# A change to a kernel

A Trainium2 kernel in Tile. Each change is traced through the code before it is run; then its result is given, and at the end why.

## The inputs

From the reference program:

~~~python
D_MODEL = 2048
BATCH = 1
SEQ = 256
DEPTH = 1
N_META = 16
HEAD_DIM = 64
RWKV_HEADS = 16
RWKV_WIDTH = RWKV_HEADS * HEAD_DIM
FOX_HEADS = 16
FOX_WIDTH = FOX_HEADS * HEAD_DIM
DECAY_LORA = 96
AAA_LORA = 96
GATE_LORA = 256
D_FF = -(-8 * D_MODEL // (3 * 256)) * 256
Q_BLOCK = 128
RMS_EPS = 1e-6
GN_EPS = 64e-5
ATTN_SCALE = HEAD_DIM ** -0.5
RWKV_SPLITS = (RWKV_WIDTH, 2 * RWKV_WIDTH, 3 * RWKV_WIDTH,
               3 * RWKV_WIDTH + DECAY_LORA, 3 * RWKV_WIDTH + DECAY_LORA + AAA_LORA)
RWKV_COLS = 3 * RWKV_WIDTH + DECAY_LORA + AAA_LORA + GATE_LORA
FOX_SPLITS = (FOX_WIDTH, 2 * FOX_WIDTH, 3 * FOX_WIDTH)
FOX_COLS = 3 * FOX_WIDTH + FOX_HEADS
N_IN = RWKV_COLS + FOX_COLS + 2 * D_MODEL
kernel_name = 'hybrid_rwkv7_fox_meta_gated_block'
F32 = jnp.float32
_drawn_inputs = setup_inputs
def setup_inputs(seed: int = 0) -> dict:
    key = jax.random.key(seed)
    ks = jax.random.split(key, 24)
    nrm = lambda k, shape, scale: jax.random.normal(k, shape, F32) * scale
    Dp = DEPTH
    return {
        'x': nrm(ks[0], (BATCH, SEQ, D_MODEL), 1.0),
        'meta_tokens': nrm(ks[1], (N_META, D_MODEL), 1.0),
        'norm1_g': 1.0 + nrm(ks[2], (Dp, D_MODEL), 0.05),
        'w_in': nrm(ks[3], (Dp, D_MODEL, N_IN), D_MODEL ** -0.5),
        'rwkv_mu': jax.random.uniform(ks[4], (Dp, RWKV_COLS), F32, 0.0, 1.0),
        'rwkv_w0': jax.random.uniform(ks[5], (Dp, RWKV_WIDTH), F32, -5.0, -1.0),
        'rwkv_w2': nrm(ks[6], (Dp, DECAY_LORA, RWKV_WIDTH), 0.5 * DECAY_LORA ** -0.5),
        'rwkv_a0': nrm(ks[7], (Dp, RWKV_WIDTH), 0.1),
        'rwkv_a2': nrm(ks[8], (Dp, AAA_LORA, RWKV_WIDTH), 0.5 * AAA_LORA ** -0.5),
        'rwkv_g2': nrm(ks[9], (Dp, GATE_LORA, RWKV_WIDTH), GATE_LORA ** -0.5),
        'rwkv_k_k': 0.85 + nrm(ks[10], (Dp, RWKV_WIDTH), 0.05),
        'rwkv_k_a': 1.0 + nrm(ks[11], (Dp, RWKV_WIDTH), 0.05),
        'rwkv_r_k': nrm(ks[12], (Dp, RWKV_HEADS, HEAD_DIM), 0.1),
        'rwkv_gn_w': 1.0 + nrm(ks[13], (Dp, RWKV_WIDTH), 0.05),
        'rwkv_gn_b': nrm(ks[14], (Dp, RWKV_WIDTH), 0.01),
        'fox_q_norm_g': 1.0 + nrm(ks[15], (Dp, HEAD_DIM), 0.05),
        'fox_k_norm_g': 1.0 + nrm(ks[16], (Dp, HEAD_DIM), 0.05),
        'fox_f_bias': jax.random.uniform(ks[17], (Dp, FOX_HEADS), F32, 1.0, 4.0),
        'w_branch_a': nrm(ks[18], (Dp, RWKV_WIDTH, D_MODEL), RWKV_WIDTH ** -0.5),
        'w_branch_b': nrm(ks[19], (Dp, FOX_WIDTH, D_MODEL), FOX_WIDTH ** -0.5),
        'w_o': nrm(ks[20], (Dp, D_MODEL, D_MODEL), D_MODEL ** -0.5),
        'norm2_g': 1.0 + nrm(ks[21], (Dp, D_MODEL), 0.05),
        'w_gate_up': nrm(ks[22], (Dp, D_MODEL, 2 * D_FF), D_MODEL ** -0.5),
        'w_down': nrm(ks[23], (Dp, D_FF, D_MODEL), D_FF ** -0.5),
    }
def setup_inputs(seed=0):
    import zlib
    import numpy as np
    out = dict(_drawn_inputs(seed))
    spreads = {}
    factors = {'rwkv_w2': 6.449,
     'rwkv_a0': 4.238,
     'rwkv_k_k': 21.54,
     'rwkv_k_a': 3.464,
     'rwkv_gn_w': 3.502,
     'rwkv_gn_b': 28.693,
     'fox_q_norm_g': 7.979,
     'fox_k_norm_g': 5.95}
    for name, (base, spread) in spreads.items():
        noise = np.random.default_rng([zlib.crc32(name.encode()), seed]).standard_normal(out[name].shape)
        drawn = base * np.exp(spread * noise) if base else spread * noise
        out[name] = __import__('jax').numpy.asarray(drawn.astype(out[name].dtype))
    for name, factor in factors.items():
        out[name] = (out[name] * factor).astype(out[name].dtype)
    return out
~~~

## The kernel

This version passes the check below. Parts that the changes do not touch are left out, as marked.

~~~python
import math
from contextlib import ExitStack
import concourse.bass as bass
import concourse.tile as tile
from concourse import mybir
from concourse._compat import with_exitstack
from concourse.masks import make_identity
F32 = mybir.dt.float32
F32R = mybir.dt.float32r
I32 = mybir.dt.int32
AF = mybir.ActivationFunctionType
ALU = mybir.AluOpType
# ... lines 13 to 15 left out
P = 128
D = 2048
NMETA = 16
T = 256
L = NMETA + T
HD = 64
MR = HD + NMETA
W = 1024
DFF = 5632
RMS_EPS = 1e-6
GN_EPS = 64e-5
KAPPA = math.exp(-0.5)
NEG = -1.0e30
R1, R2 = 0.703952253, 2.38924456
ROOT = 0.375 * R1
KT = D // P
C_FOX = 3520
C_FL = 6592
C_GATE = 6608
COLS = {}
NCOL = 0
for _n, _k in (("n1", 16), ("mu", 24), ("mu_w", 1), ("mu_a", 1), ("mu_g", 2), ("w0", 8), ("a0", 8), ("k_k", 8),
               ("k_a", 8), ("r_k", 8), ("gn_w", 8), ("gn_b", 8), ("q_g", 1), ("k_g", 1), ("n2", 16)):
    COLS[_n] = NCOL
    NCOL += _k
NLO = 464
RAWB = 4
WB = 4
ZB = 6
MB = 4
EB = 8
GATEB = 3
PSM = 4
WCOLS = 4 * L
PLACE = (0, 16, 24)
APART = (1, 32, 32)
PLACE_T = (8, 16)
# ... lines 53 to 64 stand in the diff
LANE = 24000
GAP = 250
HOLD = 3500
LERP = 2800
BIAS = 30000
STEP = 1000
NORM = 6500
SUMS = 3500
X_V = 1900
X_SC = 1600
X_EXP = 1100
X_DIV = 2600
X_PT = 2000
X_PT0 = 4400
Y_SQ = 1400
N_SUM = 2000
N_FIRST = 1800
N_ROOT = 3600
Y_KK = 2900
Y_DECAY = 1400
Y_AB = 6000
Y_MAT = 2900
Y_NEXT = 5200
Y_BONUS = 1200
Y_TRBK = 1400
Y_TRV = 1100
Y_TR0 = 1600
Y_RHS = 1400
Y_U = 1400
Y_XT = 1400
Y_QT = 1200
Y_GN = 1400
FORGET = 14000
SCALES = 2500
@with_exitstack
def hybrid_block(ctx, tc, A, out, dbg=None):
# ... lines 101 to 107 left out
    cp = ctx.enter_context(tc.tile_pool(name="cp", bufs=1))
    wp = ctx.enter_context(tc.tile_pool(name="wp", bufs=1))
    psm = ctx.enter_context(tc.tile_pool(name="psm", bufs=PSM, space=PSUM))
    psa = ctx.enter_context(tc.tile_pool(name="psa", bufs=8 - PSM, space=PSUM))
    dp = ctx.enter_context(tc.tile_pool(name="dp", bufs=1, space=DRAM))
# ... lines 113 to 126 left out
    for h in range(2):
        rows = slice(h * HD, (h + 1) * HD)
        nc.gpsimd.memset(bsum[rows, h:h + 1], 1.0)
        nc.gpsimd.memset(mup[rows, :], 1.0)
        for i, op in enumerate((ALU.is_gt, ALU.is_ge)):
            v = mup[rows, i * HD:(i + 1) * HD]
            nc.gpsimd.affine_select(out=v, in_=v, compare_op=op, fill=0.0, base=0,
                                    pattern=[[1, HD]], channel_multiplier=-1)
    for h in range(2):
        nc.gpsimd.tensor_copy(bones[:, h * HD:(h + 1) * HD], bsum[:, h:h + 1].to_broadcast([P, HD]))
# ... lines 137 to 149 left out
    nc.gpsimd.tensor_copy(allones, ones.to_broadcast([P, P]))
    xp_pool = tc.tile_pool(name="xp", bufs=1, reuse_waits="tile")
    xp = xp_pool.__enter__()
    xhl = xp.tile([P, KT, 2, L], F32R, tag="xhl", name="xhl")
# ... lines 154 to 156 left out
    lo_pool = tc.tile_pool(name="lo", bufs=1, reuse_waits="tile")
    lo = lo_pool.__enter__()
    y_pool = tc.tile_pool(name="yp", bufs=1, side="right", reuse_waits="tile")
    yp = y_pool.__enter__()
    ya = yp.tile([P, 8, T], F32, tag="ya", name="ya")
    yb = yp.tile([P, 8, T], F32, tag="yb", name="yb")
    fx_pool = tc.tile_pool(name="fx", bufs=1, side="right", reuse_waits="tile")
    fx = fx_pool.__enter__()
    rw_pool = tc.tile_pool(name="rw", bufs=1, side="right", reuse_waits="tile")
    rw = rw_pool.__enter__()
# ... lines 167 to 191 left out
    raw0 = wp.tile([P, 1024], F32, tag="raw", name="raw", bufs=RAWB)
# ... lines 193 to 203 left out
    def xsplit(i, m):
# ... lines 205 to 207 left out
        nc.vector.scalar_tensor_tensor(xl[:, k, :], src, sc, xh[:, k, :].bitcast(F32),
                                       op0=ALU.mult, op1=ALU.subtract)
    def squares(i):
        if i == 0:
            for m, src in enumerate((x0[:, :L], xs[0][:, 1, :])):
# ... lines 213 to 215 left out
        nc.vector.tensor_tensor(xsum, xsum, xs[i], op=ALU.add)
    def rsqrt_steps(pool, y, x, shape, tag):
        t = shape if pool is None else pool.tile(shape, F32, tag=tag, name=tag)
        nc.vector.tensor_scalar(y.bitcast(I32), x.bitcast(I32), -0.5, 1595932665.0, op0=ALU.mult, op1=ALU.add)
        nc.vector.tensor_tensor(t, y, y, op=ALU.mult)
        nc.vector.scalar_tensor_tensor(t, x, -1.0, t, op0=ALU.mult, op1=ALU.mult)
        nc.vector.scalar_tensor_tensor(y, t, R2, y, op0=ALU.add, op1=ALU.mult)
# ... lines 223 to 225 left out
        nc.vector.scalar_tensor_tensor(t, t, 10.0 / 3.0, t, op0=ALU.add, op1=ALU.mult)
        nc.vector.tensor_scalar(t, t, ROOT, 5.0 * ROOT, op0=ALU.mult, op1=ALU.add)
        nc.vector.tensor_tensor(y, t, y, op=ALU.mult)
        yield STEP
    def rsqrt_small(*args):
        for _ in rsqrt_steps(*args):
            pass
    def rstd1():
        parts = [et(f"{n}1").bitcast(F32R) for n in ("xqh", "xql")]
        split(*parts, xsum)
        def back():
# ... lines 237 to 240 left out
            nc.vector.tensor_scalar(ms, ps, 1.0 / D, RMS_EPS, op0=ALU.mult, op1=ALU.add)
# ... lines 242 to 246 left out
    order.__enter__()
# ... lines 248 to 252 left out
    def wload(parts, n, between=None, lay=None):
        raw = wp.tile([P, 1024], F32, tag="raw", name="raw", bufs=RAWB)
        wh = wp.tile([P, WCOLS], F32R, tag="wh", name="wh", bufs=WB)
        wl = wp.tile([P, WCOLS], F32R, tag="wl", name="wl", bufs=WB)
        if lay is not None:
            (_, _, shape, ((_, src),)), = parts
            odd, *first = lay
            nc.sync.dma_start(raw.rearrange("p (k c) -> p k c", c=shape[1]), src)
            if odd is None:
                rr = raw.rearrange("p (r c) -> p r c", c=T)
                th, tl = (t.rearrange("p (r c) -> p r c", c=L)[:, :, s:s + T] for t, s in zip((wh, wl), first))
            else:
                rr = raw.rearrange("p (j q c) -> p q j c", q=2, c=shape[1])
                th, tl = ((t if odd else t[:, s:s + 1024]).rearrange("p (q e) -> p q e", q=2)
                          [:, :, odd and s:(odd and s) + 512].rearrange("p q (j c) -> p q j c", c=shape[1])
                          for t, s in zip((wh, wl), first))
            nc.scalar.activation(th, rr, AF.Copy)
            nc.vector.tensor_tensor(tl, rr, th.bitcast(F32), op=ALU.subtract)
            return [(th, tl)]
        res = []
        for prow, c0, shape, srcs in parts:
# ... lines 274 to 277 left out
            kw = {f"d{i}": d for i, d in enumerate(shape)}
            def v(t):
                return t[:prow, c0:c0 + size].rearrange(f"p ({names}) -> p {names}", **kw)
            for sel, src in srcs:
                nc.sync.dma_start(v(raw)[sel], src)
            if between is not None:
                between(len(res))
            cs_ = slice(c0, c0 + size)
            nc.scalar.activation(wh[:prow, cs_], raw[:prow, cs_], AF.Copy)
            nc.vector.tensor_tensor(wl[:prow, cs_], raw[:prow, cs_], wh[:prow, cs_].bitcast(F32), op=ALU.subtract)
# ... lines 288 to 292 left out
    def mm3(ps, wh, wl, ah, al, first, last):
        nc.tensor.matmul(ps, wh, ah, start=first, stop=False)
        nc.tensor.matmul(ps, wh, al, start=False, stop=False)
        nc.tensor.matmul(ps, wl, ah, start=False, stop=last)
# ... lines 297 to 301 left out
    def stage(st):
        try:
            step = next(st[1]) or HOP
# ... lines 305 to 307 left out
        step, st[2] = step if isinstance(step, tuple) else (step, None)
        st[0] = clock[0] + step
# ... lines 310 to 315 left out
    def slot(ns):
# ... lines 317 to 320 left out
        group = []
        for st in due:
            if st[2] and st[2][0] == "fox":
# ... lines 324 to 326 left out
                group = [c for c in mate if c[0] <= clock[0]] + [st]
            else:
                group = [st]
                if st[2]:
                    group += [c for c in due if c[2] and c[2][0] == "fox" and st[2][1] + c[2][1] <= 8 - PSM][:1]
            break
        if group:
            clock[2] = 0.0
            for st in group:
                stage(st)
            clock[1] = clock[0] + max(GAP, MIX * clock[2])
    def finish_job():
        if pending:
            pending.pop()()
    def run(jobs):
        for load, mul in jobs:
            w = load()
            finish_job()
            pending.append(lambda w=w, mul=mul: mul(w))
    def drain():
        finish_job()
        while streams:
            stage(min(streams, key=lambda st: st[0]))
    def mm2(ps, wh, wl, act, first, last):
        if last:
            nc.tensor.matmul(ps[:, :T], wl, act[:, 0, :], start=False, stop=False)
        nc.tensor.matmul(ps.rearrange("p (a t) -> p a t", a=2), wh, act, start=first, stop=last)
        if not last:
            nc.tensor.matmul(ps[:, :T], wl, act[:, 0, :], start=False, stop=False)
    def halves(dst, ps):
        nc.scalar.activation(dst, ps[:, :T], AF.Copy)
        nc.vector.tensor_tensor(dst, dst, ps[:, T:], op=ALU.add)
    def cm_jobs(wap, nk, act, n0, n, post, alloc=main_ps, name="cm", two=True, lay=PLACE):
        box = []
        cols = wap.shape[1]
        nm, kb = cols // P, 1024 // cols
        def mk(q):
            def load():
                return wload([(P, 0, [kb, cols], [((ALL,), kblock(wap[q * kb * P:(q + 1) * kb * P, :]))])], 1024,
                             lay=lay)
            def mul(w):
                (wh, wl), = w
                if q == 0:
                    box.extend(alloc(f"{name}_{m}") for m in range(nm))
                for m in range(nm):
                    ms = slice(m * P, (m + 1) * P)
                    for k in range(kb):
                        kt = q * kb + k
                        a = act[:, kt, :, n0:n0 + n]
                        if n == T and two:
                            mm2(box[m], wh[:, k % 2, k // 2, ms], wl[:, k % 2, k // 2, ms], a, kt == 0, kt == nk - 1)
                        else:
                            mm3(box[m][:, :n], wh[:, k % 2, k // 2, ms], wl[:, k % 2, k // 2, ms], a[:, 0], a[:, 1],
                                kt == 0, kt == nk - 1)
                        slot(3 * n / 2.4)
                if q == nk // kb - 1:
                    post(box)
            return load, mul
        return [mk(q) for q in range(nk // kb)]
    def lerp(ps, rows, mucol, dst, full, later=None):
        z = zt_("z")
        d = zt_("zd")
        if full:
            nc.gpsimd.memset(z[:rows, 0:1], 0.0)
            nc.vector.tensor_tensor(z[:rows, 1:1 + L], ps[:rows, :L], rsb[:rows], op=ALU.mult)
            pr, cu, n = z[:rows, 0:L], z[:rows, 1:1 + L], L
        else:
            nc.vector.tensor_tensor(z[:rows, 0:T + 2], ps[:rows, :T + 2], rsb[:rows, NMETA - 2:], op=ALU.mult)
            pr, cu, n = z[:rows, 1:T + 1], z[:rows, 2:T + 2], T
        if later is None:
            nc.vector.tensor_tensor(d[:rows, :n], pr, cu, op=ALU.subtract)
        else:
            nc.gpsimd.tensor_tensor(d[:rows, :n], pr, cu, op=ALU.subtract)
        def finish():
            nc.vector.scalar_tensor_tensor(dst, d[:rows, :n], mucol, cu, op0=ALU.mult, op1=ALU.add)
            if later is not None:
# ... lines 403 to 405 left out
        if later is None:
# ... lines 407 to 409 left out
    def split(hi, lo_, src):
        nc.scalar.activation(hi, src, AF.Copy)
        nc.vector.tensor_tensor(lo_, src, hi.bitcast(F32), op=ALU.subtract)
# ... lines 413 to 424 left out
    def lora_jobs():
        box = []
        def mk(q):
            def load():
                raw = raw0 if q == 0 else wp.tile([P, 1024], F32, tag="raw", name="raw", bufs=RAWB)
                wh = wp.tile([P, WCOLS], F32R, tag="wh", name="wh", bufs=WB)
                wl = wp.tile([P, WCOLS], F32R, tag="wl", name="wl", bufs=WB)
                if q > 0:
                    nc.sync.dma_start(raw[:, :2 * NLO], A["lora"][q])
                if 0 < q < 7:
                    xload(q + 1)
                for k in range(2):
                    cs = slice(k * NLO, (k + 1) * NLO)
                    if q == 0 and k == 0:
                        nc.vector.tensor_copy(wh[:, cs], raw[:, cs])
                    xsplit(q, k)
                    if q > 0 or k > 0:
                        nc.scalar.activation(wh[:, cs], raw[:, cs], AF.Copy)
                    nc.vector.tensor_tensor(wl[:, cs], raw[:, cs], wh[:, cs].bitcast(F32), op=ALU.subtract)
# ... lines 444 to 447 left out
            def mul(w):
                if q == 0:
                    box.extend((main_ps if i < 2 else aux_ps)(f"lo{i}") for i in range(4))
                pw, pa, pg0, pg1 = box[:4]
                wh, wl = w
                outs = ((pw, 0, 96, 0, L), (pa, 96, 112, 0, L), (pg0, 208, P, 14, T + 2), (pg1, 208 + P, P, 14, T + 2))
                for k in range(2):
                    kt = q * 2 + k
                    if q == 0:
                        for i, (w_, x_) in enumerate(((wh, xh), (wh, xl), (wl, xh))):
                            for ps, c0, m, n0, n in outs:
                                nc.tensor.matmul(ps[:m, :n], w_[:, k, c0:c0 + m], x_[:, kt, n0:n0 + n],
                                                 start=kt == 0 and i == 0, stop=False)
                        continue
                    for ps, c0, m, n0, n in outs:
                        mm3(ps[:m, :n], wh[:, k, c0:c0 + m], wl[:, k, c0:c0 + m],
                            xh[:, kt, n0:n0 + n], xl[:, kt, n0:n0 + n], False, kt == KT - 1)
                if q == 6:
                    box.append(rstd1())
                if q == 7:
                    for i, rows in enumerate((96, 112)):
                        z = zt_(f"p{i}")
                        nc.scalar.activation(z[:rows, :L], box[i][:rows, :L], AF.Copy)
                        box[i] = z
                    spawn(token_scales(*box), SCALES)
            return load, mul
# ... lines 474 to 480 left out
    def lora_post(pw, pa, pg0, pg1):
# ... lines 482 to 484 left out
        split(twh, twl, tw[:96, :L])
        ad = zt_("ad")
        lerp(pa, 96, vc("mu_a")[:96], ad[:96, :L], True)
        split(adh, adl, ad[:96, :L])
        nc.vector.tensor_tensor(fl[flr, :], pa[flr, :L], rsb[flr], op=ALU.mult)
        nc.vector.tensor_scalar(fl[flr, :], fl[flr, :], vc("mu_a")[flr], None, op0=ALU.add)
        for i, pg in enumerate((pg0, pg1)):
# ... lines 492 to 494 left out
            split(sgh[:, i, :], sgl[:, i, :], sg[:, :T])
    def forget_gate():
# ... lines 497 to 501 left out
        nc.vector.scalar_tensor_tensor(fa[flr, :L], fl[flr, :], 0.0, fa[flr, :L], op0=ALU.min, op1=ALU.subtract)
        nc.vector.tensor_tensor_scan(fc[flr, :], ones[flr, 0:1].to_broadcast([16, L]),
                                     fa[flr, :L], 0.0, op0=ALU.mult, op1=ALU.add)
# ... lines 505 to 526 left out
        ps = aux_ps(name)
# ... lines 528 to 532 left out
    def head_norms(xs, root, dst, floor, name):
        parts = []
        for m in range(2):
            hi, lo_ = (zt_(f"{n}{name}{m}")[:, :L].bitcast(F32R) for n in ("nh", "nl"))
            split(hi, lo_, xs[m])
# ... lines 538 to 540 left out
        for m in range(2):
            ps = aux_ps(f"{name}{m}")[:, :L]
            for i, part in enumerate(parts[m]):
# ... lines 544 to 557 left out
        for m in range(2):
            nc.vector.tensor_tensor(xs[m], xs[m], zs[m], op=ALU.mult)
            nc.vector.scalar_tensor_tensor(ys[m], xs[m], -3.0, ys[m], op0=ALU.add, op1=ALU.mult)
            nc.vector.scalar_tensor_tensor(dst[:, m, :], ys[m], -0.5, dst[:, m, :], op0=ALU.mult, op1=ALU.mult)
    def rwkv_jobs(g):
        c0 = g * 256
        box = {"done": []}
        for nm in ("k", "v", "r"):
            box[nm] = et(f"{nm}{g}")
        jobs = []
        def post(nm, off, full):
            def f(pss):
                for m in range(2):
                    mc = vc("mu", off // P + g * 2 + m)
                    dst = box[nm]
                    lerp(pss[m], P, mc, dst[:, m, :] if full else dst[:, m, :T], full, box["done"])
            return f
        for nm, off, full in (("k", 1024, True), ("v", 2048, True), ("r", 0, False)):
            n0, n = (0, L) if full else (14, T + 2)
            jobs += cm_jobs(w_in[:, off + c0:off + c0 + 256], KT, xhl, n0, n, post(nm, off, full), name=f"{nm}{g}", lay=APART)
        def load():
# ... lines 579 to 581 left out
        def mul(w):
            (uh, ul), (gh, gl) = w
            gg = box["gg"] = ot(f"gg{g}")
# ... lines 585 to 591 left out
            with tc.manual_schedule(engines={nc.scalar.engine}):
                for m in range(2):
                    nc.scalar.activation(gg[:, m, :], pgs[m], AF.Copy)
                for nm, i, dh, dl, bname in (("sig", 0, twh, twl, "w0"), ("aa", 1, adh, adl, "a0")):
                    dst = box[nm] = et(f"{nm}{g}")
# ... lines 597 to 602 left out
            spawn(rwkv_bg(g, box), HOP)
        jobs.append((load, mul))
# ... lines 605 to 609 left out
    def bcast(ap, n):
        return ap.unsqueeze(1).to_broadcast([P, n, ap.shape[1]])
    def rwkv_bg(g, box):
        kr, vr, rr, sg_, ag, gg = (box[n] for n in ("k", "v", "r", "sig", "aa", "gg"))
        rr = rr[:, :, :T]
        vi = lambda n, m: vc(n, 2 * g + m)
        while len(box["done"]) < 6:
# ... lines 617 to 619 left out
        for m in range(2):
            nc.vector.tensor_scalar(kf[:, m, :], ag[:, m, :], 1.0, vi("k_a", m), op0=ALU.subtract, op1=ALU.mult)
        nc.vector.scalar_tensor_tensor(kf, kf, 1.0, kr, op0=ALU.add, op1=ALU.mult)
# ... lines 623 to 630 left out
        yield from head_norms([sq[:, m, :] for m in range(2)], root, kk,
                              lambda x_, ps: nc.vector.tensor_scalar(x_, ps, 1e-24, None, op0=ALU.max), f"ss{g}")
        yield Y_KK
        cs = et(f"cs{g}")
        for m in range(2):
            nc.vector.tensor_tensor_scan(cs[:, m, :], scanm, sg_[:, m, :], 0.0, op0=ALU.mult, op1=ALU.add)
        dd = et(f"dd{g}")
        ex = sg_
        nc.vector.tensor_tensor(ex, cs, sg_, op=ALU.subtract)
        nc.scalar.activation(ex, ex, AF.Exp, scale=-KAPPA)
        nc.scalar.activation(dd, cs, AF.Exp, scale=-KAPPA)
        nc.scalar.activation(cs, cs, AF.Exp, scale=KAPPA)
        di = cs
# ... lines 644 to 664 left out
        split(*parts, sq[:, :, :T])
        yield Y_AB
        NK = nkt(f"NK{g}")
# ... lines 668 to 685 left out
        for h in range(2):
            nc.vector.tensor_tensor(NK0[:MR, h, :, 0:NMETA],
                                    pss[h][:MR, :2 * NMETA].rearrange("p (m w) -> p m w", w=NMETA),
                                    mup[:MR, :NMETA].unsqueeze(1).to_broadcast([MR, 2, NMETA]), op=ALU.mult)
# ... lines 690 to 710 left out
        for m in range(2):
            ps = aux_ps(f"bs{g}{m}")[:, :T]
            for i, part in enumerate(parts):
# ... lines 714 to 716 left out
            nc.gpsimd.tensor_scalar(bo[:, m, :], bo[:, m, :], vi("gn_b", m), None, op0=ALU.add)
        yield Y_BONUS
        BK, SV = (bst(t, f"{t}{g}") for t in ("bt", "sv"))
# ... lines 720 to 729 left out
        ps = aux_ps(f"trv{g}")
# ... lines 731 to 738 left out
        ps = aux_ps(f"tr0{g}")
# ... lines 740 to 753 left out
        for s_ in range(31):
            n, w = s_ // 3 + 1, 31 - s_
            tv, xv = lt[:, 0:n, s_ + 1:], lx[:, 0:n, s_ + 1:]
            nc.vector.tensor_tensor(tv, lx[:, 0:n, s_:s_ + 1].to_broadcast([LANES, n, w]),
                                ln[:, s_:s_ + 1, s_ + 1:].to_broadcast([LANES, n, w]), op=ALU.mult)
            nc.vector.tensor_tensor(xv, xv, tv, op=ALU.add)
# ... lines 760 to 771 left out
        def step(c, S, BK, SV, NK, X, Y):
            last, first = c == 3, c < 0
            nt = NMETA if first else HD
            ii = lambda m: m if first else m * 4 + c
            mine = slice(0, 2) if first else slice(c, c + 5, 4)
# ... lines 777 to 783 left out
            yield Y_RHS, ("chain", 1 if first else 2)
# ... lines 785 to 788 left out
            if not first:
# ... lines 790 to 801 left out
            if not first:
# ... lines 803 to 805 left out
            if not last:
                S2 = st_(f"S{g}{c}")
                dcb = dc[:, :, c + 1:c + 2].to_broadcast([P, 2, HD])
                src = pv2(ps)
                if not first:
                    Sa = st_(f"Sa{g}{c}")
                    nc.vector.tensor_tensor(Sa, src, S0, op=ALU.add)
# ... lines 813 to 817 left out
            if not first:
                nc.scalar.activation(Y.rearrange("p (m c) v -> p m c v", m=2)[:, :, c, :], pv2(psy), AF.Copy)
            yield HOP if last else (HOP, ("chain", 1))
        S = [None]
        SVm = SV
        meta_steps = step(-1, S, BK0, SV0, NK0, X0, None)
# ... lines 824 to 828 left out
        ps = aux_ps(f"QT{g}")
        up, dn = (lambda h: slice(h * HD, h * HD + 32)), (lambda h: slice(h * HD + 32, h * HD + HD))
        for i in range(8):
            for h in range(2):
                pe_mm(ps[dn(h), 32 * i:32 * i + 32], N12[up(h), i, :], XT[up(h), i, :], start=True, stop=True)
        for h in range(2):
            nc.scalar.activation(QT[dn(h)].rearrange("p i s -> p (i s)"), ps[dn(h), 0:256], AF.Copy)
        next(meta_steps)
        yield Y_QT, ("chain", 2)
        ps = aux_ps(f"X12{g}")
        for i in range(8):
            for h in range(2):
                pe_mm(ps[up(h), 32 * i:32 * i + 32], QT[dn(h), i, :], X[dn(h), i, 32:64], start=True, stop=True)
# ... lines 842 to 844 left out
        Y = mt(f"Y{g}")
        for c in range(4):
            yield from step(c, S, BK, SV, NK, X, Y)
        s1 = rw.tile([P, 8], F32, tag="g8", name=f"s1{g}", bufs=4)
        s2 = rw.tile([P, 8], F32, tag="g8", name=f"s2{g}", bufs=4)
        nc.vector.tensor_reduce(s1, Y, axis=AX.X, op=ALU.add)
        nc.vector.tensor_scalar(s1, s1, 1.0 / HD, None, op0=ALU.mult)
        nc.vector.tensor_tensor(Y, Y, s1.unsqueeze(2).to_broadcast([P, 8, HD]), op=ALU.subtract)
# ... lines 853 to 855 left out
        nc.vector.tensor_reduce(s2, ysq, axis=AX.X, op=ALU.add)
        nc.vector.tensor_scalar(s1, s2, 1.0 / HD, GN_EPS, op0=ALU.mult, op1=ALU.add)
        yield from rsqrt_steps(rw, s2, s1, [P, 8], "gt")
        nc.vector.tensor_tensor(Y, Y, s2.unsqueeze(2).to_broadcast([P, 8, HD]), op=ALU.mult)
        yield NORM
        ps = aux_ps(f"yT{g}")
# ... lines 862 to 872 left out
        for m in range(2):
            nc.vector.scalar_tensor_tensor(yg[:, m, :], yg[:, m, :], vi("gn_w", m), bo[:, m, :],
                                           op0=ALU.mult, op1=ALU.add)
# ... lines 876 to 884 left out
    def fox_jobs(g):
# ... lines 886 to 895 left out
        def q_norms(sqs):
            for i, (d, ps) in enumerate(head_sums(hs, sqs, f"fss{g}")):
                nc.vector.tensor_scalar(d, ps, 1.0 / HD, eps1[:, i:i + 1], op0=ALU.mult, op1=ALU.add)
            yield from rsqrt_steps(fx, hr, hs, [P, 8], "ht")
            nc.vector.tensor_tensor(hs, hs, hr, op=ALU.mult)
            ready.append(1)
        def k_norms(sqs):
# ... lines 903 to 905 left out
            yield from head_norms(sqs, root, kn,
                                  lambda x_, ps: nc.vector.scalar_tensor_tensor(
                                      x_, ps, 1.0 / HD, epsw, op0=ALU.mult, op1=ALU.add), f"fk{g}")
            ready.append(1)
        def post(dst, n):
            def f(pss):
                sqs = []
                for m in range(2):
                    ps = pss[m]
                    if dst is vv:
# ... lines 916 to 918 left out
                    if dst is qn:
# ... lines 920 to 925 left out
                if dst is vv:
                    spawn(fox_bg(g, qn, kn, vv, hs, hr, ready), HOP)
                else:
                    spawn((q_norms if dst is qn else k_norms)(sqs), SUMS)
            return f
        for off, dst, n0, n in ((0, qn, NMETA, T), (1024, kn, 0, L), (2048, vv, 0, L)):
            jobs += cm_jobs(w_in[:, off + c0:off + c0 + 256], KT, xhl, n0, n, post(dst, n), name=f"f{off}{g}",
                            lay=PLACE if dst is qn else APART)
        return jobs
    def fox_bg(g, qn, kn, vv, hs, hr, ready):
# ... lines 936 to 947 left out
        while len(ready) < 2 or not gate_done:
# ... lines 949 to 952 left out
        cmb = cmask.unsqueeze(1).to_broadcast([P, 2, P])
        def biases(m):
# ... lines 955 to 957 left out
            nc.sync.dma_start(bias, ncd[h0:h0 + 2, :].unsqueeze(0).to_broadcast([P, 2, L]))
            for h in range(2):
                for t, b_ in enumerate((b1[:, h, :], bias[:, h, :])):
                    nc.gpsimd.tensor_scalar(b_, bias[:, h, :NMETA + (t + 1) * P], cq[:, t, h0 + h:h0 + h + 1],
                                            hs[:, qc(t, m, h)], op0=ALU.add, op1=ALU.mult)
            nc.gpsimd.tensor_tensor(b1[:, :, d0], b1[:, :, d0], cmb, op=ALU.add)
            nc.gpsimd.tensor_tensor(bias[:, :, d1], bias[:, :, d1], cmb, op=ALU.add)
            return b1, bias
        nq = [NMETA + P, L]
        def scores(m, b1, bias):
# ... lines 968 to 974 left out
            for t in range(2):
                n = nq[t]
                for h in range(2):
# ... lines 978 to 980 left out
                    nc.vector.tensor_tensor_reduce(s[:, :n], pss[h][:, cq_[t]], bb, 1.0, -3.0e38, op0=ALU.add,
# ... lines 982 to 1025 left out
    with tc.manual_schedule(engines={nc.scalar.engine, nc.vector.engine}):
        warm = cp.tile([P, 1], F32, tag="warm", name="warm")
        nc.scalar.activation(warm, bsum[:, 0:1], AF.Exp)
        run(lora_jobs())
# ... lines 1030 to 1038 left out
    def gate_jobs():
        j, b = todo.pop(0)
        def post(pss):
            for m in range(2):
                if gt is None:
# ... lines 1044 to 1046 left out
                    spilled.add((j, b))
# ... lines 1048 to 1050 left out
        return cm_jobs(w_in[:, col:col + 256], KT, xhl, NMETA, T, post, name=f"zg{b}{j}")
    for g in range(4):
        run(rwkv_jobs(g))
        run(fox_jobs(g))
        for _ in range(BETWEEN if g < 3 else 0):
            run(gate_jobs())
    while len(todo) > 1:
        run(gate_jobs())
# ... lines 1059 to 1061 left out
    rw_pool.__exit__(None, None, None)
    fx_pool.__exit__(None, None, None)
    gt_pool = tc.tile_pool(name="gt", bufs=1, reuse_waits="tile")
    gt = gt_pool.__enter__()
    ys_pool = tc.tile_pool(name="ys", bufs=1, side="right", reuse_waits="tile")
    ys = ys_pool.__enter__()
    yas = ys.tile([P, 8, 2, L], F32R, tag="yas", name="yas")
    ybs = ys.tile([P, 8, 2, L], F32R, tag="ybs", name="ybs")
    mg_pool = tc.tile_pool(name="mg", bufs=1, side="right", reuse_waits="tile")
    mgp = mg_pool.__enter__()
    mgh = mgp.tile([P, KT, T], F32R, tag="mgh", name="mgh")
    mgl = mgp.tile([P, KT, T], F32R, tag="mgl", name="mgl")
    def split_group(g):
        for dst, src in ((yas, ya), (ybs, yb)):
            gs = slice(2 * g, 2 * g + 2)
            split(dst[:, gs, 0, NMETA:], dst[:, gs, 1, NMETA:], src[:, gs])
    def branch_jobs(j):
        tl = gate_tile(j)
        for b in range(2):
            if (j, b) in spilled:
                nc.sync.dma_start(tl[:, b], zgd[j, :, b])
        jobs = []
        def post(b):
            def f(pss):
                if b == 0:
                    tf = tl.rearrange("p b m t -> p (b m) t")
                    nc.vector.tensor_tensor(tf, tf, bcast(rsb[:, NMETA:], 4), op=ALU.mult)
                    nc.scalar.activation(tl, tl, AF.Sigmoid)
                for m in range(2):
                    nc.vector.tensor_tensor(tl[:, b, m, :], pss[m][:, :T], tl[:, b, m, :], op=ALU.mult)
                if b == 1:
                    nc.vector.tensor_tensor(tl[:, 0], tl[:, 0], tl[:, 1], op=ALU.add)
                    split(mgh[:, 2 * j:2 * j + 2, :], mgl[:, 2 * j:2 * j + 2, :], tl[:, 0])
            return f
        for b, (wn, act) in enumerate((("w_branch_a", yas), ("w_branch_b", ybs))):
            jobs += cm_jobs(A[wn][0][:, j * 256:(j + 1) * 256], 8, act, NMETA, T, post(b),
                            alloc=aux_ps, name=f"br{b}{j}", two=False, lay=APART)
        return jobs
    ahead = gate_jobs()
    for g, job in enumerate(ahead):
        run([job])
        split_group(g)
    for j in range(8):
        run(branch_jobs(j))
    finish_job()
    order.__exit__(None, None, None)
    gt_pool.__exit__(None, None, None)
    lo_pool.__exit__(None, None, None)
    xp_pool.__exit__(None, None, None)
# ... lines 1111 to 1117 stand in the diff
    def tm_jobs(wap, nk, ah, al, post, name, lay=PLACE_T):
        box = []
        def mk(q):
            def load():
                return wload([(P, 0, [2, 512], [((ALL,), kblock(wap[q * 256:(q + 1) * 256, :]))])], 1024,
                             lay=(None, *lay))
            def mul(w):
                (wh, wl), = w
                if q == 0:
                    box.extend(main_ps(f"{name}_{t}") for t in range(2))
                end = q == nk // 2 - 1
                for k, t in ((0, 0), (1, 0), (0, 1), (1, 1)):
                    kt = q * 2 + k
                    ts_ = slice(t * P, (t + 1) * P)
                    first, last = kt == 0, kt == nk - 1
                    o = box[t].rearrange("p (a c) -> p a c", a=2)
                    hi, lo_ = wh[:, 2 * k:2 * k + 2], wl[:, 2 * k:2 * k + 2]
                    nc.tensor.matmul(o, ah[:, kt, ts_], hi, start=first, stop=False)
                    nc.tensor.matmul(o, al[:, kt, ts_], hi, start=False, stop=False)
                    nc.tensor.matmul(o, ah[:, kt, ts_], lo_, start=False, stop=last)
                    if end and k == 1:
                        post(t, box[t])
            return load, mul
        return [mk(q) for q in range(nk // 2)]
    for j in range(4):
        js = slice(j * 512, (j + 1) * 512)
        nc.sync.dma_start(hh[:, :, js], x[:, js].rearrange("(t p) c -> p t c", p=P))
        def post(t, ps, j=j, js=js):
            nc.vector.tensor_tensor(hh[:, t, js], ps, hh[:, t, js], op=ALU.add)
            jk = hp.tile([P, 512], F32, tag="jk", name=f"jk{j}{t}", bufs=2)
            nc.scalar.activation(jk, hh[:, t, js], AF.Square, accum_out=ss2[:, t, j:j + 1])
            if t == 0:
                return
            for k in range(4 * j, 4 * j + 4):
# ... lines 1152 to 1154 left out
                tmp = hp.tile([P, T], F32, tag="htmp", name=f"htmp{k}", bufs=3)
                nc.vector.tensor_scalar(tmp, pt, vc("n2", k), None, op0=ALU.mult)
                split(hts[:, k, 0, NMETA:], hts[:, k, 1, NMETA:], tmp)
        run(tm_jobs(A["w_o"][0][:, js], KT, mgh, mgl, post, f"wo{j}"))
    finish_job()
    nc.vector.tensor_reduce(rs2, ss2, axis=AX.X, op=ALU.add)
    ms2 = hp.tile([P, 2], F32, tag="ms2", name="ms2")
    nc.vector.tensor_scalar(ms2, rs2, 1.0 / D, RMS_EPS, op0=ALU.mult, op1=ALU.add)
    rsqrt_small(hp, rs2, ms2, [P, 2], "rst2")
    obs = [hp.tile([P, P], F32, tag="ob", name=f"ob{t}", bufs=2) for t in range(2)]
    for t in range(2):
        nc.vector.tensor_copy(obs[t], rs2[:, t:t + 1].to_broadcast([P, P]))
    def spread():
        prb = aux_ps("prb")[:, :T]
        for t in range(2):
            pe_tr(prb[:, t * P:(t + 1) * P], obs[t], ident)
        nc.vector.tensor_copy(rsb2, prb)
        return
        yield
    spawn(spread(), SPREAD)
    dump("hh", hh)
    mg_pool.__exit__(None, None, None)
    ys_pool.__exit__(None, None, None)
    y_pool.__exit__(None, None, None)
    ap_pool = tc.tile_pool(name="ap", bufs=1, side="right", reuse_waits="tile")
    acp = ap_pool.__enter__()
    NF = DFF // P
    ach = acp.tile([P, NF, T], F32R, tag="ach", name="ach")
    acl = acp.tile([P, NF, T], F32R, tag="acl", name="acl")
    wgu = A["w_gate_up"][0]
    for j in range(DFF // 512):
        gs = [hp.tile([P, T], F32, tag="ga", name=f"ga{j}{m}", bufs=8) for m in range(4)]
        def post_gate(pss, gs=gs):
            for g, ps in zip(gs, pss):
                halves(g, ps)
                nc.vector.tensor_tensor(g, g, rsb2, op=ALU.mult)
                nc.scalar.activation(g, g, AF.Silu)
        def post_up(pss, gs=gs, j=j):
            for m, (g, ps) in enumerate(zip(gs, pss)):
                ub = hp.tile([P, T], F32, tag="ub", name=f"ub{j}{m}", bufs=2)
                halves(ub, ps)
                nc.vector.tensor_tensor(ub, ub, rsb2, op=ALU.mult)
                nc.vector.tensor_tensor(ub, ub, g, op=ALU.mult)
                split(ach[:, 4 * j + m, :], acl[:, 4 * j + m, :], ub)
        run(cm_jobs(wgu[:, j * 512:(j + 1) * 512], KT, hts, NMETA, T, post_gate, name=f"gt{j}"))
        run(cm_jobs(wgu[:, DFF + j * 512:DFF + (j + 1) * 512], KT, hts, NMETA, T, post_up, alloc=aux_ps, name=f"up{j}"))
    wdn = A["w_down"][0]
# ... lines 1202 to 1209 stand in the diff
            fs, ps_ = slice(at, at + n), slice(fast[at], fast[at] + n)
            at += n
            h = lambda k, t: acp_h[:, ps_, k, t, :].bitcast(F32)
            l = lambda k, t: acp_l[:, ps_, k, t, :].bitcast(F32)
            f = [sst[:, fs, i, 1, :] for i in range(3)] + [acp_l[:, ps_, 0, 1, :]]
            hi = [sst[:, fs, i, 0, :] for i in range(3)] + [acp_h[:, ps_, 0, 1, :]]
            f32 = [hp.tile([P, T], F32, tag="ga", name=f"s{at}{i}", bufs=8)[:, :n * P].rearrange("p (i c) -> p i c", c=P)
# ... lines 1217 to 1231 stand in the diff
                nc.scalar.activation(hi[i], f32[i], AF.Copy)
                nc.vector.tensor_tensor(f[i], f32[i], hi[i].bitcast(F32), op=ALU.subtract)
            yield PAIRS
    def a_of(i, k, t):
        return acp_h[:, i, k, t, :], acp_l[:, i, k, t, :]
    def s_of(i, n):
        return a_of(i, 0, 1) if n == 3 else tuple(sst[:, fast.index(i), n, a, :] for a in range(2))
    def rows(ap):
        return ap.rearrange("p (r c) -> p r c", c=T)
    def product(ps, a, w, half, first, last):
        o = ps.rearrange("p (a c) -> p a c", a=2)
        hi, lo_ = (x_[:, 2 * half:2 * half + 2] for x_ in w)
        nc.tensor.matmul(o, a[0], hi, start=first, stop=False)
        nc.tensor.matmul(o, a[1], hi, start=False, stop=False)
        nc.tensor.matmul(o, a[0], lo_, start=False, stop=last)
        slot(3 * 512 / 2.4)
    def split_tiles():
        return [wp.tile([P, WCOLS], F32R, tag=t, name=t, bufs=WB).rearrange("p (r c) -> p r c", c=L)[:, :, s:s + T]
                for t, s in zip(("wh", "wl"), PLACE_T)]
    def slow_jobs(i, cg, cs, end):
        def mk(x_):
            def load():
                j = 2 * cg + x_
                return wload([(P, 0, [2, 512], [((ALL,), kblock(wdn[i * 256:(i + 1) * 256, j * 512:(j + 1) * 512]))])],
                             1024, lay=(None, *PLACE_T))
            def mul(w):
                if not cs:
                    cs.extend(main_ps(f"dn{cg}{n}") for n in range(4))
                first = i == slow[0]
                for t in range(2):
                    for k in range(2):
                        product(cs[2 * t + x_], a_of(i, k, t), w[0], k, first and k == 0, end and k == 1)
                    if end:
# ... lines 1265 to 1325 stand in the diff
        for c in range(512 // n):
            cs_ = slice(j * 512 + c * n, j * 512 + (c + 1) * n)
            nc.vector.tensor_tensor(hh[:, t, cs_], ps[:, c * n:(c + 1) * n], hh[:, t, cs_], op=ALU.add)
            (nc.scalar if c else nc.sync).dma_start(out[0][t * P:(t + 1) * P, cs_], hh[:, t, cs_])
# ... lines 1330 to 1341 stand in the diff
def _laid_out(inputs):
    import numpy as np
    a = {n: np.asarray(v) for n, v in inputs.items()}
    h = np.concatenate([a["meta_tokens"], a["x"][0]], axis=0)
    hT = h.T.reshape(KT, P, L).transpose(1, 0, 2)
    w = a["w_in"][0]
    lora = np.concatenate([w[:, 3072:3264], w[:, C_FL:C_FL + 16], w[:, 3264:3520]], axis=1)
    lora = lora.reshape(KT // 2, 2, P, NLO).transpose(0, 2, 1, 3).reshape(KT // 2, P, 2 * NLO)
    cols = np.zeros((P, NCOL), np.float32)
    def put(name, v):
        c = COLS[name]
        if v.shape[0] > P:
            cols[:, c:c + v.shape[0] // P] = v.reshape(-1, P).T
        else:
            cols[:v.shape[0], c] = v
    mu = a["rwkv_mu"][0]
    put("n1", a["norm1_g"][0])
    put("mu", mu[0:3072])
    put("mu_w", mu[3072:3168])
    put("mu_a", np.concatenate([mu[3168:3264], a["fox_f_bias"][0]]))
    put("mu_g", mu[3264:3520])
    for name in ("w0", "a0", "k_k", "k_a", "gn_w", "gn_b"):
        put(name, a["rwkv_" + name][0])
    put("r_k", a["rwkv_r_k"][0].reshape(-1))
    for name in ("q", "k"):
        put(name + "_g", np.concatenate([a[f"fox_{name}_norm_g"][0]] * 2))
    put("n2", a["norm2_g"][0])
    hT0 = np.concatenate([hT[:, 0], a["norm1_g"][0][:P, None]], axis=1)
    return {"hT0": hT0, "hT": hT, "lora": lora, "cols": cols}
def kernel(**inputs):
    import numpy as _np
    import concourse.bacc as _bacc
    import concourse.tile as _tile
    from concourse import mybir as _mybir
# ... lines 1376 to 1379 left out
    for name in _INS + list(laid):
# ... lines 1381 to 1388 left out
~~~

## The check

Each version is built for the chip and then run in the instruction-level simulator with its race detector on. The run must end, and the outputs must be finite and agree with the reference within bounds. A version can fail by a data race, a semaphore race, a deadlock, NaN or inf, wrong values, a read of memory that it has not written, or a refusal by the build. The simulator fills memory that was never written with NaN and refuses most reads of bytes that still belong to an earlier tile. Tile gives a tile its slot at its first write; tiles of one tag take their slots in the order in which the code first writes them, while other ready work may be reordered; a deadlock over slots is found when the kernel is built.

## Change 1, to the kernel above

~~~diff
--- before.py
+++ after.py
@@ -53,12 +53,15 @@
 LANES = 108
 BETWEEN = 2
 MIX = 0.47
-FAST = [0, 1, 2, 3, 4, 5, 6]
+FAST = list(range(7))
 BATCHES = (2, 2, 2, 1)
 SLOW = list(range(7, 22))
-ORDER = [SLOW[:8] + [i for pair in zip(FAST, SLOW[8:]) for i in pair],
-         [i for n, f in enumerate(FAST) for i in (SLOW[2 * n], f, SLOW[2 * n + 1])] + SLOW[14:]]
+LEAD = (12, 2)
+EVERY = ((1, 2), (1, 1))
+TOGETHER = (3, 2)
 PAIRS = 5500
+FETCH = 4
+KEPT = 5
 HOP = 3050
 SPREAD = 12000
 PREP = 5200
@@ -1111,7 +1114,8 @@
     hp_pool = tc.tile_pool(name="hp", bufs=1, reuse_waits="tile")
     hp = hp_pool.__enter__()
     hh = hp.tile([P, 2, D], F32, tag="hh", name="hh")
-    hts = hp.tile([P, KT, 2, L], F32R, tag="hts", name="hts")
+    ht_pool = tc.tile_pool(name="ht", bufs=1, reuse_waits="tile")
+    hts = ht_pool.__enter__().tile([P, KT, 2, L], F32R, tag="hts", name="hts")
     ss2 = hp.tile([P, 2, 4], F32, tag="ss2", name="ss2")
     rs2 = hp.tile([P, 2], F32, tag="rs2", name="rs2")
     rsb2 = hp.tile([P, T], F32, tag="rsb2", name="rsb2")
@@ -1202,8 +1206,11 @@
     fast = FAST
     slow = [i for i in range(NF // 2) if i not in fast]
     acp_h, acp_l = (t.rearrange("p (i k) (t c) -> p i k t c", k=2, t=2) for t in (ach, acl))
-    sst = hp.tile([P, KT, 2, L], F32R, tag="hts", name="sst").rearrange("p k a t -> p (k a t)")
-    sst = sst[:, :len(fast) * 6 * P].rearrange("p (i s a c) -> p i s a c", i=len(fast), s=3, a=2)
+    finish_job()
+    ht_pool.__exit__(None, None, None)
+    dn_pool = tc.tile_pool(name="dnp", bufs=1, reuse_waits="tile")
+    dn = dn_pool.__enter__()
+    sst = dn.tile([P, len(fast), 3, 2, P], F32R, tag="sst", name="sst")
     def sums_of_pairs():
         at = 0
         for n in BATCHES:
@@ -1217,15 +1224,15 @@
                    for i in range(4)]
             def tt(i, x_, y_, op):
                 nc.vector.tensor_tensor(f32[i], x_, y_, op=op)
-            tt(0, h(0, 1), h(1, 1), ALU.add)
+            tt(0, h(0, 1), h(1, 1), ALU.subtract)
             tt(0, f32[0], l(0, 1), ALU.add)
-            tt(0, f32[0], l(1, 1), ALU.add)
+            tt(0, f32[0], l(1, 1), ALU.subtract)
             tt(1, f32[0], h(0, 0), ALU.subtract)
             tt(1, f32[1], l(0, 0), ALU.subtract)
             tt(2, h(0, 0), h(0, 1), ALU.subtract)
             tt(2, f32[2], l(0, 0), ALU.add)
             tt(2, f32[2], l(0, 1), ALU.subtract)
-            tt(3, h(1, 0), f32[1], ALU.subtract)
+            tt(3, f32[1], h(1, 0), ALU.add)
             tt(3, f32[3], l(1, 0), ALU.add)
             yield PAIRS
             for i in range(4):
@@ -1265,61 +1272,65 @@
                         post(cg, t, x_, cs[2 * t + x_])
             return load, mul
         return [mk(0), mk(1)]
-    def fast_jobs(i, cg, cs, ps, end):
+    def fast_steps(i, cg, cs, ps, end):
+        first = i == fast[0]
         box = {}
         def b(k, x_):
             return wdn[i * 256 + k * P:i * 256 + (k + 1) * P, cg * 1024 + x_ * 512:cg * 1024 + (x_ + 1) * 512]
+        def tile_of():
+            return dn.tile([P, 1024], F32, tag="tt", name="tt", bufs=KEPT)
+        def halved(n):
+            t = box["t"]
+            w = split_tiles()
+            split(*(x_[:, :2 * n] for x_ in w), rows(t)[:, :2 * n])
+            return w
         def load0():
-            ra, rb = (wp.tile([P, 1024], F32, tag="raw", name="raw", bufs=RAWB) for _ in range(2))
-            nc.sync.dma_start(ra, wdn[i * 256:i * 256 + P, cg * 1024:(cg + 1) * 1024])
-            for x_ in range(2):
-                nc.sync.dma_start(rb[:, (1 - x_) * 512:(2 - x_) * 512], b(1, x_))
-            box["r"] = rows(ra), rows(rb)
-            w = split_tiles()
-            split(*(t[:, 0:2] for t in w), box["r"][0][:, 0:2])
+            t = box["t"] = tile_of()
+            nc.sync.dma_start(t[:, :512], b(0, 0))
+            nc.sync.dma_start(t[:, 512:], b(1, 1))
+        def split0():
+            t = box["t"]
+            w = halved(2)
+            nc.gpsimd.dma_start(t.rearrange("p (x c) -> p x c", x=2),
+                                b(0, 1).unsqueeze(1).to_broadcast([P, 2, 512]), accum_op=ALU.add)
             return w
-        def load1():
-            w = split_tiles()
-            split(*w, box["r"][1])
+        def split1():
+            t = box["t"]
+            w = halved(2)
+            nc.gpsimd.dma_start(t[:, :512], b(1, 1), accum_op=ALU.add)
+            nc.sync.dma_start(t[:, 512:], b(1, 0))
             return w
-        def load2():
-            (b11, b12), (b22, b21) = ([r[:, 0:2], r[:, 2:4]] for r in box["r"])
-            w, v = split_tiles(), split_tiles()
-            ts = [rows(hp.tile([P, 1024], F32, tag="tt", name="tt", bufs=2)) for _ in range(2)]
-            t1, t2, t3, t4 = (t[:, 2 * n:2 * n + 2] for t in ts for n in range(2))
-            for o, x_, y_ in ((t1, b12, b11), (t2, b22, t1), (t3, b22, b12), (t4, b21, t2)):
-                nc.vector.tensor_tensor(o, x_, y_, op=ALU.subtract)
-            split(*w, ts[0])
-            box["v"] = v, ts[1]
+        def split2():
+            t = box["t"]
+            w = halved(2)
+            nc.gpsimd.dma_start(t[:, :512], b(1, 0), accum_op=ALU.add)
             return w
-        def load3():
-            v, t = box["v"]
-            split(*v, t)
-            return v
-        first = i == fast[0]
+        def split3():
+            return halved(1)
         def mul0(w):
             if not ps:
                 ps.extend(aux_ps(f"dnp{cg}{n}") for n in range(4))
             product(ps[0], a_of(i, 0, 0), w, 0, first, end)
+            product(cs[1], s_of(i, 3), w, 1, False, False)
         def mul1(w):
-            product(cs[1], s_of(i, 3), w, 0, False, False)
+            product(ps[1], s_of(i, 0), w, 0, first, end)
+            product(ps[3], s_of(i, 2), w, 1, first, end)
+        def mul2(w):
+            product(ps[2], s_of(i, 1), w, 0, first, end)
             product(cs[0], a_of(i, 1, 0), w, 1, False, False)
-        def mul2(w):
-            product(ps[1], s_of(i, 0), w, 0, first, end)
-            product(ps[2], s_of(i, 1), w, 1, first, end)
         def mul3(w):
-            product(ps[3], s_of(i, 2), w, 0, first, end)
-            product(cs[2], a_of(i, 1, 1), w, 1, False, False)
+            product(cs[2], a_of(i, 1, 1), w, 0, False, False)
             if end:
                 sums_of_products(cg, ps)
-        return [(load0, mul0), (load1, mul1), (load2, mul2), (load3, mul3)]
+        return load0, [(split0, mul0), (split1, mul1), (split2, mul2), (split3, mul3)]
     def sums_of_products(cg, ps):
         p1, p5, p6, p7 = ps
         h11, h12, h21, h22 = (hh[:, t, (2 * cg + x_) * 512:(2 * cg + x_ + 1) * 512] for t in range(2) for x_ in range(2))
         u = hp.tile([P, 512], F32, tag="jk", name=f"u{cg}", bufs=2)
         nc.scalar.activation(u, p1, AF.Copy)
-        for o, x_ in ((u, p6), (h11, p1), (h12, p5), (h12, u), (u, p7), (h22, p5), (h21, u), (h22, u)):
-            nc.vector.tensor_tensor(o, x_, o, op=ALU.add)
+        for o, x_, op in ((u, p6, ALU.add), (h11, p1, ALU.add), (h12, p5, ALU.add), (h12, u, ALU.subtract),
+                          (u, p7, ALU.add), (h22, p5, ALU.add), (h21, u, ALU.add), (h22, u, ALU.subtract)):
+            nc.vector.tensor_tensor(o, o, x_, op=op)
     def post(cg, t, x_, ps):
         j = 2 * cg + x_
         n = 256 if j == 3 else 512
@@ -1330,12 +1341,32 @@
     spawn(sums_of_pairs(), 2 * PAIRS)
     for cg in range(2):
         cs, ps = [], []
-        for i in ORDER[cg]:
-            if i in fast:
-                run(fast_jobs(i, cg, cs, ps, i == fast[-1]))
-            else:
-                run(slow_jobs(i, cg, cs, i == ORDER[cg][-1]))
+        plain = [job for i in SLOW for job in slow_jobs(i, cg, cs, i == SLOW[-1])]
+        quick, at = [], 0
+        while at < len(FAST):
+            group = [fast_steps(i, cg, cs, ps, i == FAST[-1]) for i in FAST[at:at + TOGETHER[cg]]]
+            quick += [(load if n == 0 else None, steps[n]) for n in range(4) for load, steps in group]
+            at += TOGETHER[cg]
+        loads = [load for load, _ in quick]
+        lead, (slow_n, quick_n) = LEAD[cg], EVERY[cg]
+        def ahead(n):
+            for k in range(n):
+                if loads[k] is not None:
+                    loads[k]()
+                    loads[k] = None
+        run(plain[:lead])
+        del plain[:lead]
+        n = 0
+        while n < len(quick):
+            ahead(min(n + FETCH, len(quick)))
+            run([step for _, step in quick[n:n + quick_n]])
+            n += quick_n
+            k = min(slow_n, len(plain) - 2)
+            run(plain[:k])
+            del plain[:k]
+        run(plain)
     finish_job()
+    dn_pool.__exit__(None, None, None)
     hp_pool.__exit__(None, None, None)
     ap_pool.__exit__(None, None, None)
 _INS = ['x', 'w_in', 'rwkv_w2', 'rwkv_a2', 'rwkv_g2', 'w_branch_a', 'w_branch_b', 'w_o', 'w_gate_up', 'w_down']
~~~

### Trace

1. The hunks, in order.
 - Constants: `ORDER` goes. `LEAD`, `EVERY`, `TOGETHER`, `FETCH = 4` and `KEPT = 5` come in. `FAST` keeps its values.
 - `hts` moves from pool `hp` to its own pool `ht`.
 - `finish_job()`, then `ht` closes and `dnp` opens. `sst` becomes a tile `[P, 7, 3, 2, P]` of `dnp`.
 - `sums_of_pairs`: three operations change sign.
 - `fast_steps` replaces `fast_jobs`. Tag `tt` (5 slots, in `dn`) is filled by `nc.sync` DMAs and accumulating `nc.gpsimd` DMAs, and the products are re-paired.
 - `sums_of_products`: two subtractions, and operands swapped to `(o, o, x_)`.
 - The driver loop is rewritten, and `dn_pool.__exit__` is added.

2. Is the new algebra still a 2x2 product? Write A11=a(0,0), A12=a(1,0), A21=a(0,1), A22=a(1,1), with B11, B12, B21, B22 as b(k, x).
 - Sums: S0=A21-A22, S1=S0-A11, S2=A11-A21, S3=S1+A12. The low parts carry the same signs: `l(0,1)` added and `l(1,1)` subtracted, `l(0,0)` subtracted, `l(1,0)` added.
 - The tile `t` goes through [B11|B22], [B11+B12|B22+B12], [B11+B12+B22|B21], and the sum of all four.
 - Products: p1=A11·B11, p5=S0(B11+B12), p7=S2(B12+B22), p6=S1(B11+B12+B22). Also cs[1]+=S3·B22, cs[0]+=A12·B21, cs[2]+=A22·(all).

3. Evaluation of the four outputs.
 - C11 = p1+A12B21, correct.
 - C12 = p5-(p1+p6)+S3B22. The S0 terms leave -S0B22, which S3B22 cancels. A11(B11+B12+B22)-A11B11-A11B22 leaves A11B12, and A12B22 remains. Correct.
 - C21: p1+p6+p7 = (A21-A22)B11-A22(B12+B22). Adding A22·(all) gives A21B11+A22B21. Correct.
 - C22 = p5-u = S0B12+A22B12+A22B22 = A21B12+A22B22. Correct.
 - The order in `sums_of_products` matches: `(h12, u, ALU.subtract)` comes before `(u, p7, ALU.add)`, and `(h22, u, ALU.subtract)` after it. Each operation has at most one PSUM input.

4. Are halves and shapes right? `halved(2)` fills rows 0:4 of a `[P,4,T]` view and `halved(1)` rows 0:2. `mul3` reads half 0 only, so no unwritten row is read. The tile's first column block is half 0 and its second half 1, as the products use them. `product` receives the list [wh, wl], which it unpacks by `for x_ in w`.

5. Are the accumulation flags in emission order?
 - Groups with `TOGETHER[0]=3` are (0,1,2), (3,4,5), (6). With 2 they are (0,1), (2,3), (4,5), (6).
 - Within a step i=0 comes first, so `first` opens ps[0], ps[1], ps[3] and ps[2] before any other fast index writes them. i=6 is alone and last, so `end` closes them. Each output is a whole 512-column bank, so no two groups share a bank.
 - cs is opened by i=7, `plain[0]` and `plain[1]`. LEAD is 12 and 2, and `run` emits the pending mul before queuing the next, so both precede the first `mul0`.

6. Does a fast product land on cs after its stop?
 - cg=0: 30 plain jobs, 12 lead, 18 left. There are 14 trips of two quick steps and one plain, leaving 4.
 - cg=1: 28 left and 28 trips. `len(plain) - 2` reaches zero after 26 trips, and the last two run empty lists.
 - The two jobs of i=21 therefore come last in both cases. The final `mul3` is emitted by the `finish_job` inside the next plain run, before `post`, so the `hh` sums precede the output DMAs.

7. Is `sst` written before its first read in code order? The stream starts at 2·5500=11000 and takes two stages per batch. Batch 0 (i=0,1) splits at about 16500, batch 1 (2,3) at 27500, batch 2 at 38500 and batch 3 at 49500. The lead holds 12·4 products of 640 ns, or 30720. i=0 is first used there, and i=2 at about 35840. Group 1 takes 21 products plus six plain jobs, about 28800, so i=3 starts near 59500. Margins are several microseconds. `slot` is partly left out, but its printed spacing is `max(GAP, MIX * clock[2])`, and only this stream is known to be due.

8. Can the `tt` slots lock?
 - At n=0 `ahead(4)` loads three tiles. At n=10 `ahead(14)` loads i=3 and i=4, making five.
 - At n=12 the load of i=5 needs a sixth and reuses i=0's slot. Its last reader, `split3` of quick[9], was emitted at n=8. Nothing later is needed, so no cycle.
 - In cg=1 four are live at most before the older ones have been emitted.
 - For wh and wl, one job is pending and one loaded, under `WB = 4`.

9. Are the accumulating DMAs legal and ordered?
 - The Trainium skill's page on DMA allows accumulation only from GpSimd, which is the issuer, with fp32 on both sides, so no cast. It also says each destination element should be named once while a source may repeat: the destination view is `[P,2,512]` without overlap, and the broadcast is on the source.
 - It warns too that an accumulate next to another access of the same bytes needs that access's completion. Every such access is to one Tile tile: the sync load, the `split` reads, then the accumulate. Tile's tracking gives the write-after-write and write-after-read waits.
 - In `split1` the sync DMA writes `t[:, 512:]` while the accumulate touches `t[:, :512]`: disjoint.

10. Do the pools close cleanly? `finish_job()` emits the last up mul, the last reader of `hts`, before `ht` exits. `dnp` is left-side, nested in `hp` and closed before it. Later `hp` tags after `ht` opens resemble `cp.tile(... tag="warm")` after `xp` opened. Space: `hts` 34816 plus two `tt` 8192 was 43008 bytes; now `sst` 21504 plus five `tt` 20480 is 41984, which is smaller.

11. Do names collide? `ahead` was a list, last used before its redefinition. `at` is local in `sums_of_pairs`. `dn` is local elsewhere. `box["t"]` is set by `load0` through `ahead` before `split0`, since `FETCH` exceeds each trip's step count.

12. Forecast: no fault found. The riskiest new access is the accumulating `nc.gpsimd.dma_start` into `t` right after the split. It is closed by `halved(2)` preceding it on the same tracked tile. What remains is how the builder and simulator treat the accumulating DMA with a broadcast source. A pass is expected.

Verdict before the run: it passes the check (chance of passing: 83 in 100).

### Result

The version passed the check.

## Why change 1 passed

A near version read memory that it had not written, or went out of bounds:

~~~text
RuntimeError: Attempt to read data for psum tensor dn11_15356 (id: 467) accessed memory that's potentially conflicting with
  - dn01_14389 (line 117, id: 459)
~~~

From that version to this one:

~~~diff
--- before.py
+++ after.py
@@ -57,5 +57,5 @@
 BATCHES = (2, 2, 2, 1)
 SLOW = list(range(7, 22))
-LEAD = (12, 1)
+LEAD = (12, 2)
 EVERY = ((1, 2), (1, 1))
 TOGETHER = (3, 2)
@@ -1362,6 +1362,7 @@
             run([step for _, step in quick[n:n + quick_n]])
             n += quick_n
-            run(plain[:slow_n])
-            del plain[:slow_n]
+            k = min(slow_n, len(plain) - 2)
+            run(plain[:k])
+            del plain[:k]
         run(plain)
     finish_job()
~~~

The easiest place to break was bank `cs[1]` at the start of `cg=1`. The fast `mul0` adds to it with `product(cs[1], s_of(i, 3), w, 1, False, False)`, which never sets `start`. Only the slow job with `x_=1` and `i == slow[0]` opens it, and that job is `plain[1]`. With `LEAD = (12, 2)` it is queued in the lead, and `run` emits each pending mul before queuing the next.

The near version had 1 for `cg=1`. `plain[0]` opened `cs[0]` and `cs[2]`. Then quick step 0 was emitted ahead of `plain[1]`, so `dn11` got its first matmul with `start=False`. That matmul adds onto what the bank holds, and the message names it: a read of `dn11` against `dn01`, the tile that was `cs[1]` in `cg=0`. The deciding rule comes from the code's flags and the Trainium skill's PSUM page: without `first_mm`, a matmul adds where the written bit is set.

The cap `k = min(slow_n, len(plain) - 2)` follows from the longer lead. Of 30 plain jobs 28 remain for 28 trips; uncapped, the `x_=0` job of `i=21` would precede the last quick step, and `mul3` would add to `cs[2]` after its `stop` and `post` (not run).

On a chip. No chip run of this version is shown, and a pass in the simulator leaves that open.

The trace in hindsight. The forecast was right. Step 5 decided it: "LEAD is 12 and 2", so `plain[0]` and `plain[1]` both precede the first `mul0`. Step 6 closed the other end: 28 jobs left, 28 trips, the cap reached after 26. Step 7 partly rests on `slot`, of which lines are left out, and step 10 on an analogy with `cp` and `xp`. Step 12 left open the accumulating DMA with a broadcast source; the pass settles that for the build and the simulator only.

To carry over. When slow and fast jobs that share accumulators are reordered, check for each PSUM bank that the job with `start=True` is emitted before any job that only adds, and the one with `stop` after all of them, counting the one-job delay of the pending queue.
